# A change to a kernel

A Trainium2 kernel in Tile for eight cores. Each change is traced through the code before it is run; then its result is given, and at the end why.

## The inputs

From the reference program:

~~~python
D_MODEL = 1024
BATCH = 1
SEQ = 512
DEPTH = 2
CHUNK = 64
EPS = 1e-6
POOL_WINDOWS = (2, 4, 8, 16)
POOL_GROUP = D_MODEL // 4
POOL_WIDTH = 4 * POOL_GROUP
SGU_LEN = 128
SGU_HEAD_DIM = 128
SGU_WIDTH = D_MODEL
SGU_HEADS = SGU_WIDTH // SGU_HEAD_DIM
GLA_HEADS = 4
GLA_KW = D_MODEL // 2
GLA_VW = D_MODEL
GLA_DK = GLA_KW // GLA_HEADS
GLA_DV = GLA_VW // GLA_HEADS
GLA_RANK = 16
GLA_TAU = 16.0
SB_HEAD_DIM = 128
SB_WIDTH = D_MODEL
SB_HEADS = SB_WIDTH // SB_HEAD_DIM
SB_QBLOCK = 128
EVEN_SIZES = (POOL_WIDTH, SGU_WIDTH, SGU_WIDTH, POOL_WIDTH + SGU_WIDTH)
ODD_SIZES = (GLA_KW, GLA_KW, GLA_VW, GLA_RANK, SB_WIDTH, SB_WIDTH, SB_WIDTH, GLA_VW + SB_WIDTH)
EVEN_IN = sum(EVEN_SIZES)
ODD_IN = sum(ODD_SIZES)
EVEN_MIX = POOL_WIDTH + SGU_WIDTH
ODD_MIX = GLA_VW + SB_WIDTH
N_EVEN = (DEPTH + 1) // 2
N_ODD = DEPTH // 2
kernel_name = "hybrid_pool_sgu_gla_stickbreak_adaln"
_drawn_inputs = setup_float32
def setup_float32(seed: int = 0) -> dict:
    key = jax.random.key(0)
    ks = jax.random.split(key, 20)
    nrm = lambda k, shape, s: jax.random.normal(k, shape, jnp.float32) * s
    return {
        "x": nrm(ks[0], (BATCH, SEQ, D_MODEL), 1.0),
        "c": nrm(ks[1], (BATCH, D_MODEL), 1.0),
        "ada_w": nrm(ks[2], (DEPTH, D_MODEL, 3 * D_MODEL), 0.5 * D_MODEL ** -0.5),
        "ada_b": nrm(ks[3], (DEPTH, 3 * D_MODEL), 0.02),
        "norm_g": 1.0 + nrm(ks[4], (DEPTH, D_MODEL), 0.05),
        "even_in_w": nrm(ks[5], (N_EVEN, D_MODEL, EVEN_IN), D_MODEL ** -0.5),
        "pool_w": nrm(ks[6], (N_EVEN, 4, POOL_GROUP, POOL_GROUP), POOL_GROUP ** -0.5),
        "pool_scale": 1.0 + nrm(ks[7], (N_EVEN, POOL_WIDTH), 0.1),
        "sgu_norm_g": 1.0 + nrm(ks[8], (N_EVEN, SGU_WIDTH), 0.05),
        "sgu_w": nrm(ks[9], (N_EVEN, SGU_HEADS, SGU_LEN, SGU_LEN), SGU_LEN ** -0.5),
        "sgu_b": 1.0 + nrm(ks[10], (N_EVEN, SGU_HEADS, SGU_LEN), 0.1),
        "even_out_w": nrm(ks[11], (N_EVEN, EVEN_MIX, D_MODEL), EVEN_MIX ** -0.5),
        "odd_in_w": nrm(ks[12], (N_ODD, D_MODEL, ODD_IN), D_MODEL ** -0.5),
        "gla_gate_w": nrm(ks[13], (N_ODD, GLA_RANK, GLA_KW), GLA_RANK ** -0.5),
        "gla_gate_b": nrm(ks[14], (N_ODD, GLA_KW), 0.1),
        "gla_norm_g": 1.0 + nrm(ks[15], (N_ODD, GLA_HEADS, GLA_DV), 0.05),
        "odd_out_w": nrm(ks[16], (N_ODD, ODD_MIX, D_MODEL), ODD_MIX ** -0.5),
        "final_g": 1.0 + nrm(ks[17], (D_MODEL,), 0.05),
    }
def setup_float32(seed=0):
    import zlib
    import numpy as np
    out = dict(_drawn_inputs(seed))
    spreads = {}
    factors = {'pool_scale': 4.38,
     'sgu_norm_g': 8.0,
     'sgu_b': 3.662,
     'gla_gate_b': 8.0,
     'gla_norm_g': 8.0}
    for name, (base, spread) in spreads.items():
        noise = np.random.default_rng([zlib.crc32(name.encode()), seed]).standard_normal(out[name].shape)
        drawn = base * np.exp(spread * noise) if base else spread * noise
        out[name] = __import__('jax').numpy.asarray(drawn.astype(out[name].dtype))
    for name, factor in factors.items():
        out[name] = (out[name] * factor).astype(out[name].dtype)
    return out
def setup_inputs():
    return {k: jnp.asarray(v).astype(jnp.bfloat16) for k, v in setup_float32(0).items()}
~~~

## The kernel

This version passes the check below.

~~~python
from concourse import mybir
import concourse.bass as bass
BF = mybir.dt.bfloat16
F32 = mybir.dt.float32
AF = mybir.ActivationFunctionType
ALU = mybir.AluOpType
RG = [list(range(8))]
H = 2
HS = 512 // H
NT = HS // 128
RW = HS // 8
EPS = 1e-6
ET = mybir.EngineType
def input_shard_spec():
    ax = ("core_a", "core_b", "hbm")
    return {"ada_w": (None, None, ax), "ada_b": (None, ax)}
def kernel(tc, ins, outs):
    nc = tc.nc
    V, A, T, G, S = nc.vector, nc.scalar, nc.tensor, nc.gpsimd, nc.sync
    PS = bass.MemoryType.PSUM
    with (
        tc.sbuf_pool(name="sb", bufs=1) as cp,
        tc.sbuf_pool(name="wk", bufs=2) as wk,
        tc.tile_pool(name="pp", bufs=4, space=PS) as pp,
        tc.tile_pool(name="pz", bufs=4, space=PS) as pz,
        tc.manual_schedule(engines={ET.PE, ET.Activation, ET.DVE, ET.Pool, ET.SP}),
    ):
        def ct(name, shape, dt=BF):
            return cp.tile(shape, dt, name=name)
        def P(shape=(128, 512), dt=F32):
            return pp.tile(list(shape), dt, name="pp")
        def Z(shape=(128, 512), dt=F32):
            return pz.tile(list(shape), dt, name="pz")
        def W(name, shape, dt=BF, bufs=2):
            return wk.tile(list(shape), dt, name=name, bufs=bufs)
        pid = S.partition_id()
        apid = A.partition_id()
        vpid = V.partition_id()
        pg = pid // 2
        ph = pid % 2
        SYNC = mybir.DependencyInfo(mybir.DependencyClass.Sync, mybir.DependencyReason.DATA)
        def load(out, in_, after=None, eng=None):
            d = (eng or S).dma_start(out=out, in_=in_)
            if after is not None:
                tc.add_manual_dep(d.ins, after.ins.name, SYNC, reason="load after send")
            return d
        def w3(ap):
            return ap.rearrange("(k p) c -> p k c", p=128)
        ew = ins["even_in_w"][0]
        ow = ins["odd_in_w"][0]
        xsrc = ins["x"][0]
        cr = ct("cr", [8, 128])
        vr = ct("vr", [30, 128])
        vr2 = ct("vr2", [3, 128])
        adaw = [cp.tile([128, 8, 384], BF, name=f"adaw{l}", tag="adaw") for l in range(2)]
        wav = ct("wav", [128, 8, 384])
        wt0 = [ct(f"wt0{i}", [128, 8, 128]) for i in range(3)]
        sgw = ct("sgw", [128, 128])
        sgb = ct("sgb", [128, 128])
        poolw = ct("poolw", [128, 2, 128])
        wo = [ct(f"wo{l}", [128, 2, 1024]) for l in range(2)]
        xo = ct("xo", [H * RW, 1024])
        glw = ct("glw", [128, 8, 16])
        gw = ct("gw", [17, 128])
        wt1 = {nm: ct("w1" + nm, [128, 8, 128]) for nm in ("gq", "gk", "sk", "sq", "ga", "gb")}
        wvv = ct("wvv", [128, 8, 256])
        W1OFF = dict(gq=(0, pg), gk=(512, pg), sk=(3088, pid), sq=(2064, pid), ga=(5136, pid), gb=(6160, pid))
        def load1(nm, after=None):
            off, reg = W1OFF[nm]
            load(wt1[nm][:], w3(ow[:, bass.ds(reg * 128 + off, 128)]), after)
        def load0(i, after=None):
            load(wt0[i][:], w3(ew[:, bass.ds(pid * 128 + (3072, 4096, 1024)[i], 128)]), after)
        for h in range(H):
            load(xo[h * RW:(h + 1) * RW, :], xsrc[bass.ds(apid * RW + h * HS, RW), :], eng=A)
        A.preload_act_table_set("exp_and_others")
        load(cr[:], ins["c"].rearrange("b (k p) -> (b k) p", p=128))
        load(adaw[0][:], w3(ins["ada_w"][0]))
        load(vr[0:16, :], ins["norm_g"].rearrange("l (k p) -> (l k) p", p=128))
        load(vr[16:22, :], ins["ada_b"].rearrange("l (k p) -> (l k) p", p=128))
        load(vr[22:30, :], ins["final_g"].rearrange("(k p) -> k p", p=128))
        load(wav[:, :, 0:256], w3(ew[:, bass.ds(pg * 256, 256)]))
        def loads_a(after):
            load(wav[:, :, 256:384], w3(ew[:, bass.ds(pid * 128 + 2048, 128)]), after)
            load0(0, after)
            load0(1, after)
            load0(2, after)
        def loads_a2(after):
            load(poolw[:], ins["pool_w"][0].rearrange("g (k p) d -> p (g k) d", p=128)[:, bass.ds(pg * 2, 2), bass.ds(ph * 128, 128)], after)
            load(sgw[:], ins["sgu_w"][0][bass.ds(pid, 1), :, :].rearrange("h t s -> (h t) s"), after)
            load(vr2[0:1, :], ins["pool_scale"][:, bass.ds(pid * 128, 128)], after)
            load(vr2[1:2, :], ins["sgu_norm_g"][:, bass.ds(pid * 128, 128)], after)
            load(vr2[2:3, :], ins["gla_norm_g"][0].rearrange("(o h) v -> o (h v)", o=1)[:, bass.ds(pid * 128, 128)], after)
            load(sgb[:], ins["sgu_b"][0][bass.ds(pid, 1), :].broadcast_to([128, 128]), after)
            load(wo[0][:, 0, :], ins["even_out_w"][0][bass.ds(pid * 128, 128), :], after)
            load(wo[0][:, 1, :], ins["even_out_w"][0][bass.ds(pid * 128 + 1024, 128), :], after)
        def loads_ada1(after):
            load(adaw[1][:], w3(ins["ada_w"][1]), after)
            load(glw[:], w3(ow[:, 2048:2064]), after)
            load(gw[0:16, :], ins["gla_gate_w"][0][:, bass.ds(pg * 128, 128)], after)
            load(gw[16:17, :], ins["gla_gate_b"][:, bass.ds(pg * 128, 128)], after)
        def loads_wvv(after):
            load(wvv[:, :, 0:128], w3(ow[:, bass.ds(pid * 128 + 1024, 128)]), after)
            load(wvv[:, :, 128:256], w3(ow[:, bass.ds(pid * 128 + 4112, 128)]), after)
        def loads_wo1(after):
            load(wo[1][:, 0, :], ins["odd_out_w"][0][bass.ds(pid * 128, 128), :], after)
            load(wo[1][:, 1, :], ins["odd_out_w"][0][bass.ds(pid * 128 + 1024, 128), :], after)
        epsc = ct("epsc", [128, 1], F32)
        V.memset(epsc[:], EPS)
        onec = ct("onec", [128, 1], F32)
        V.memset(onec[:], 1.0)
        onesb = ct("onesb", [128, 128])
        V.memset(onesb[:], 1.0)
        ident = ct("ident", [128, 128])
        G.affine_select(ident[:], onesb[:], [[1, 128]], ALU.is_equal, 0.0, base=0, channel_multiplier=-1)
        up01 = ct("up01", [128, 128])
        G.affine_select(up01[:], onesb[:], [[1, 128]], ALU.is_ge, 0.0, base=0, channel_multiplier=-1)
        st01 = ct("st01", [128, 128])
        attm = ct("attm", [128, 128])
        tri = ct("tri", [128, 128])
        negb = ct("negb", [128, 128])
        negu = ct("negu", [128, 128])
        nego = ct("nego", [128, 128])
        dif = ct("dif", [128, 128], F32)
        tp1 = ct("tp1", [128, 128], F32)
        wtab = ct("wtab", [128, 8], F32)
        wsel = ct("wsel", [128, 1], F32)
        winv = ct("winv", [128, 1], F32)
        cnt = ct("cnt", [128, 128], F32)
        msk = ct("msk", [128, 128], F32)
        bd0 = ct("bd0", [128, 128])
        bd = ct("bd", [128, 128])
        bpv = ct("bpv", [128, 128])
        pt = ct("pt", [8, 8], F32)
        ptb = ct("ptb", [8, 8], F32)
        psel = ct("psel", [8, 128])
        ngw = ct("ngw", [17, 128])
        V.memset(pt[:], 1.0)
        nhalf = ct("nhalf", [128, RW], F32)
        V.memset(nhalf[:], -0.5)
        def const_pool():
            G.iota(dif[:], [[1, 128]], base=0, channel_multiplier=-1, allow_small_or_imprecise_dtypes=True)
            G.iota(tp1[:], [[1, 128]], base=1, channel_multiplier=0, allow_small_or_imprecise_dtypes=True)
            G.affine_select(st01[:], onesb[:], [[1, 128]], ALU.is_gt, 0.0, base=0, channel_multiplier=-1)
            G.affine_select(ptb[:], pt[:], [[-2, 4], [0, 2]], ALU.is_ge, 0.0, base=0, channel_multiplier=1)
            G.affine_select(pt[:], ptb[:], [[2, 4], [0, 2]], ALU.is_ge, 0.0, base=1, channel_multiplier=-1)
        def const_band():
            for g in range(4):
                V.memset(wtab[:, 2 * g:2 * g + 2], float(2 ** (g + 1)))
            V.tensor_copy(out=wsel[:], in_=wtab[:, bass.ds(vpid, 1)])
            V.reciprocal(out=winv[:], in_=wsel[:])
            V.tensor_scalar(out=cnt[:], in0=tp1[:], scalar1=wsel[:], scalar2=None, op0=ALU.min)
            V.reciprocal(out=cnt[:], in_=cnt[:])
            V.scalar_tensor_tensor(out=msk[:], in0=dif[:], scalar=wsel[:], in1=up01[:], op0=ALU.is_lt, op1=ALU.mult)
            V.tensor_tensor(out=cnt[:], in0=msk[:], in1=cnt[:], op=ALU.mult)
            V.tensor_tensor(out=bd0[:], in0=cnt[:], in1=ident[:], op=ALU.subtract)
            V.scalar_tensor_tensor(out=bd[:], in0=msk[:], scalar=winv[:], in1=ident[:], op0=ALU.mult, op1=ALU.subtract)
            V.tensor_scalar(out=dif[:], in0=dif[:], scalar1=128.0, scalar2=wsel[:], op0=ALU.add, op1=ALU.is_lt)
            V.tensor_scalar(out=bpv[:], in0=dif[:], scalar1=winv[:], scalar2=None, op0=ALU.mult)
        def const_l1():
            V.tensor_copy(out=attm[:], in_=up01[:])
            V.memset(attm[0:64, 64:128], 0.0)
            V.tensor_scalar(out=tri[:], in0=attm[:], scalar1=-1.0 / 16.0, scalar2=None, op0=ALU.mult)
            V.tensor_scalar(out=negb[:], in0=st01[:], scalar1=1.0, scalar2=30000.0, op0=ALU.subtract, op1=ALU.mult)
            V.tensor_scalar(out=negu[:], in0=st01[:], scalar1=1.0, scalar2=None, op0=ALU.subtract)
            V.memset(nego[:], -1.0)
            V.tensor_scalar(out=psel[:], in0=onesb[0:8, :], scalar1=pt[:, bass.ds(vpid, 1)], scalar2=None, op0=ALU.mult)
            for h in range(H):
                V.memset(glr[h][:], 1.0)
        FW = 8 * RW
        adas = [ct(f"adas{l}", [128, 3], F32) for l in range(2)]
        adar = [ct(f"adar{l}", [128, 8, 3], F32) for l in range(2)]
        xs_ = [ct(f"xsn{h}", [128, 8, RW]) for h in range(H)]
        xr = [ct(f"xrc{h}", [128, 8, FW]) for h in range(H)]
        ssvs = [ct(f"ssvs{h}", [128, NT], F32) for h in range(H)]
        ssvr = [ct(f"ssvr{h}", [128, 8, NT], F32) for h in range(H)]
        snd = [[cp.tile([128, 8, FW], BF, name=f"snd{l}{h}", tag=f"snd{h}") for h in range(H)] for l in range(2)]
        rcv = [[ct(f"rcv{l}{h}", [128, 8, FW]) for h in range(H)] for l in range(2)]
        hs = [ct(f"hs{h}", [128, FW]) for h in range(H)]
        hr = [ct(f"hr{h}", [128, 8, FW]) for h in range(H)]
        ssgs = [ct(f"ssgs{h}", [1, HS]) for h in range(H)]
        ssgr = [ct(f"ssgr{h}", [8, HS]) for h in range(H)]
        fs = [ct(f"fs{h}", [RW, 1024]) for h in range(H)]
        fr = [ct(f"fr{h}", [RW, 8, 1024]) for h in range(H)]
        glr = [ct(f"glr{h}", [17, HS]) for h in range(H)]
        allr = [t[:] for t in adar + xr + ssvr + rcv[0] + rcv[1] + hr + ssgr + fr]
        with tc.collective(replica_groups=RG, shared_outs=allr, sems=2 + 7 * H) as cc:
            sem_i = [0]
            ev = {}
            def bc(out, in_, repeat=None, rearrange=None):
                s = cc.sems[sem_i[0]]
                sem_i[0] += 1
                kw = dict(repeat=repeat) if repeat else dict(rearrange=rearrange)
                inc = cc.remote_dma_broadcast_einops(out, in_, remote_sem=s, **kw)
                cc.wait_inc(s, inc, acquire=[out])
            def rpow(out, in_, n):
                V.tensor_scalar(out=out, in0=in_, scalar1=n * EPS, scalar2=None, op0=ALU.add)
                p, f = out.shape
                G.tensor_tensor(out=out, in0=out, in1=nhalf[0:p, 0:f], op=ALU.pow)
            def rstd(out, in_, n, tmp, pn=128):
                A.activation(tmp, in_, AF.Ln, scale=1.0 / n, bias=epsc[0:pn, :])
                A.activation(out, tmp, AF.Exp, scale=-0.5)
            vT = ct("vT", [128, 30], F32)
            vT2 = ct("vT2", [128, 3], F32)
            sc = ct("sc", [128, 8])
            Gl = [ct(f"Gl{l}", [128, 8], F32) for l in range(2)]
            gt = [ct(f"gt{l}", [128, 8], F32) for l in range(2)]
            fg = ct("fg", [128, 8], F32)
            def vrows(dst, src, n):
                vps = P((128, n), BF)
                T.transpose(vps[:], src[:], ident[0:n, 0:n])
                V.tensor_copy(out=dst[:], in_=vps[:])
            def ada(l):
                ps = P((128, 4))
                for j in range(3):
                    for k in range(8):
                        T.matmul(ps[:, j:j + 1], adaw[l][:, k, j * 128:(j + 1) * 128], sc[:, k:k + 1], start=(k == 0), stop=(k == 7))
                ev[f"ada{l}"] = V.scalar_tensor_tensor(out=adas[l][:], in0=ps[:, 0:3], scalar=0.5, in1=vT[:, 16 + 3 * l:19 + 3 * l], op0=ALU.mult, op1=ALU.add)
                bc(adar[l][:], adas[l][:], repeat="R p f -> S p R f")
            def afl(l):
                return adar[l][:].rearrange("p r f -> p (r f)")
            def ada_post(l):
                V.scalar_tensor_tensor(out=Gl[l][:], in0=afl(l)[:, 8:16], scalar=1.0, in1=vT[:, 8 * l:8 * l + 8], op0=ALU.add, op1=ALU.mult)
            def gt_post(l):
                V.tensor_scalar(out=gt[l][:], in0=afl(l)[:, 16:24], scalar1=0.5, scalar2=None, op0=ALU.mult)
            hT0 = [ct(f"hT0{h}", [128, 8, HS]) for h in range(H)]
            a_sb = [ct(f"a{t}", [128, 384]) for t in range(4)]
            yT = [[ct(f"yT{l}{h}", [128, 2, HS]) for h in range(H)] for l in range(2)]
            wsT = ct("wsT", [128, 128])
            xoT = ct("xoT", [128, 8, H * RW])
            x1 = [ct(f"x1{h}", [128, 8, RW]) for h in range(H)]
            st0 = {}
            def silu_t(name, ps):
                t = W("sgt", (128, HS), F32)
                A.activation(t[:], ps, AF.Tanh, scale=0.5)
                o = W(name, (128, HS))
                V.scalar_tensor_tensor(out=o[:], in0=t[:], scalar=1.0, in1=ps, op0=ALU.add, op1=ALU.mult)
                return o
            def silu_e(name, ps):
                e = W("sge", (128, HS))
                A.activation(e[:], ps, AF.Exp, scale=-1.0)
                V.tensor_scalar(out=e[:], in0=e[:], scalar1=1e18, scalar2=None, op0=ALU.min)
                l = W("sgl", (128, HS), F32)
                A.activation(l[:], e[:], AF.Ln, bias=onec[:])
                A.activation(e[:], l[:], AF.Exp, scale=-1.0)
                o = W(name, (128, HS))
                V.tensor_tensor(out=o[:], in0=ps, in1=e[:], op=ALU.mult)
                return o
            def sgu_setup():
                ps = P((128, 128), BF)
                T.transpose(ps[:], sgw[:], ident[:])
                V.tensor_tensor(out=wsT[:], in0=ps[:], in1=up01[:], op=ALU.mult)
            def xo_setup():
                ps = P((128, 8, H * RW), BF)
                for k in range(8):
                    T.transpose(ps[:, k, :], xo[:, k * 128:(k + 1) * 128], ident[0:H * RW, 0:H * RW])
                A.copy(out=xoT[:], in_=ps[:])
            def hev(h):
                for k in range(8):
                    src = xr[h][:, :, k * RW:(k + 1) * RW]
                    V.tensor_scalar(out=hT0[h][:, k, :].rearrange("p (r j) -> p r j", j=RW), in0=src, scalar1=Gl[0][:, k:k + 1], scalar2=afl(0)[:, k:k + 1], op0=ALU.mult, op1=ALU.add)
            def va(h, t):
                tt = h * NT + t
                ps = P((128, 384))
                for k in range(8):
                    T.matmul(ps[:], hT0[h][:, k, t * 128:(t + 1) * 128], wav[:, k, :], start=(k == 0), stop=(k == 7))
                vj = W("vj", (128, 128), bufs=1)
                ev[f"ssv{h}"] = A.activation(vj[:], ps[:, 256:384], AF.Square, accum_out=ssvs[h][:, t:t + 1])
                V.tensor_copy(out=a_sb[tt][:], in_=ps[:])
            def ssv_x(h):
                bc(ssvr[h][:], ssvs[h][:], repeat="R p f -> S p R f")
            def p0(h, i):
                ps = P((128, HS))
                for k in range(8):
                    T.matmul(ps[:], wt0[i][:, k, :], hT0[h][:, k, :], start=(k == 0), stop=(k == 7))
                if i < 2:
                    st0[h, i] = silu_t(f"sg0{i}", ps[:])
                else:
                    ug = W("ug", (128, HS))
                    V.tensor_tensor(out=ug[:], in0=ps[:], in1=st0[h, 1][:], op=ALU.mult)
                    st0[h, "ug"] = ug
            def pool(h):
                pT = W("pT", (128, 2, HS))
                ps = P((128, 2, HS))
                for c in range(2):
                    for t in range(NT):
                        tt = h * NT + t
                        o = ps[:, c, t * 128:(t + 1) * 128]
                        T.matmul(o, a_sb[tt][:, c * 128:(c + 1) * 128], (bd0 if tt == 0 else bd)[:], start=True, stop=(tt == 0))
                        if tt:
                            T.matmul(o, a_sb[tt - 1][:, c * 128:(c + 1) * 128], bpv[:], start=False, stop=True)
                A.copy(out=pT[:], in_=ps[:])
                st0[h, "pT"] = pT
            def poolwm(h):
                ps = P((128, HS))
                for c in range(2):
                    T.matmul(ps[:], poolw[:, c, :], st0[h, "pT"][:, c, :], start=(c == 0), stop=(c == 1))
                V.scalar_tensor_tensor(out=yT[0][h][:, 0, :], in0=ps[:], scalar=vT2[:, 0:1], in1=st0[h, 0][:], op0=ALU.mult, op1=ALU.mult)
            def sgu_pre(h):
                sv = W("ssv", (128, NT), F32)
                V.tensor_reduce(out=sv[:], in_=ssvr[h][:].rearrange("p r t -> p t r"), axis=mybir.AxisListType.X, op=ALU.add)
                rs = W("rsv", (128, NT), F32)
                rpow(rs[:], sv[:], 1024)
                st0[h, "rs"] = rs
            def sgu(h):
                ps = P((128, HS))
                rs = st0[h, "rs"]
                for t in range(NT):
                    tt = h * NT + t
                    vh = W("vh", (128, 128))
                    V.tensor_scalar(out=vh[:], in0=a_sb[tt][:, 256:384], scalar1=rs[:, t:t + 1], scalar2=32.0, op0=ALU.mult, op1=ALU.mult)
                    T.matmul(ps[:, t * 128:(t + 1) * 128], vh[:], wsT[:], start=True, stop=True)
                zb = W("zb", (128, HS))
                V.scalar_tensor_tensor(out=zb[:].rearrange("p (t s) -> p t s", t=NT), in0=ps[:].rearrange("p (t s) -> p t s", t=NT), scalar=vT2[:, 1:2], in1=sgb[:].unsqueeze(1).broadcast_to([128, NT, 128]), op0=ALU.mult, op1=ALU.add)
                V.tensor_tensor(out=yT[0][h][:, 1, :], in0=zb[:], in1=st0[h, "ug"][:], op=ALU.mult)
            def oproj(l, h):
                sv = snd[l][h][:].rearrange("p s (k j) -> p s k j", j=RW)
                for k in range(8):
                    g = afl(1)[:, 16 + k:17 + k] if l == 1 else gt[0][:, k:k + 1]
                    ps = P((128, 8, RW))
                    for c in range(2):
                        T.matmul(ps[:], wo[l][:, c, k * 128:(k + 1) * 128], yT[l][h][:, c, :], start=(c == 0), stop=(c == 1))
                    if k % 2 == 1:
                        ev[f"snd{l}{h}"] = V.tensor_scalar(out=sv[:, :, k, :], in0=ps[:], scalar1=g, scalar2=None, op0=ALU.mult)
                    else:
                        A.mul(out=sv[:, :, k, :], in_=ps[:], mul=g)
                bc(rcv[l][h][:], snd[l][h][:], rearrange="R p S f -> S p R f")
            def bck(ap):
                return ap.unsqueeze(2).broadcast_to([128, 8, RW])
            def red_mm(l, h, res):
                ps = P((128, 8, RW))
                T.matmul(ps[:], ident[:], res, start=True, stop=False)
                for r in range(8):
                    T.matmul(ps[:], ident[:], rcv[l][h][:, r, :].rearrange("p (k j) -> p k j", j=RW), start=False, stop=(r == 7))
                return ps
            def red0(h):
                ps = red_mm(0, h, xoT[:, :, h * RW:(h + 1) * RW])
                sq = W("sqx", (128, 8, RW), bufs=1)
                A.activation(sq[:], ps[:], AF.Square)
                xg = W("xg", (128, 8, RW))
                V.tensor_tensor(out=xg[:], in0=ps[:], in1=bck(Gl[1][:]), op=ALU.mult)
                A.copy(out=x1[h][:], in_=ps[:])
                sp = P((128, RW))
                for k in range(8):
                    T.matmul(sp[:], onesb[:], sq[:, k, :], start=(k == 0), stop=(k == 7))
                rs = W("rsx", (128, RW))
                rst = W("rsxt", (128, RW), F32)
                rstd(rs[:], sp[:], 1024, rst[:])
                V.tensor_tensor(out=xg[:], in0=xg[:], in1=rs[:].unsqueeze(1).broadcast_to([128, 8, RW]), op=ALU.mult)
                ev[f"hs{h}"] = V.tensor_tensor(out=hs[h][:].rearrange("p (j k) -> p k j", j=RW), in0=xg[:], in1=bck(afl(1)[:, 0:8]), op=ALU.add)
                bc(hr[h][:], hs[h][:], repeat="R p f -> S p R f")
            vv = [ct(f"vv{t}", [128, 256]) for t in range(4)]
            sqT = ct("sqT", [128, 512])
            skT = ct("skT", [128, 512])
            state = ct("state", [128, 128], F32)
            stb = {}
            s1 = [{} for _ in range(H)]
            def h1(h, k):
                return hr[h][:].rearrange("p r (j k) -> p (r j) k", k=8)[:, :, k]
            def projT(h, w, m=128):
                ps = P((m, HS))
                for k in range(8):
                    T.matmul(ps[:], w[:, k, :], h1(h, k), start=(k == 0), stop=(k == 7))
                return ps
            def gates(h, i):
                s1[h]["g" + "ab"[i]] = silu_e(f"s1{i}{h}", projT(h, wt1["g" + "ab"[i]])[:])
            def skp(h):
                c = slice(h * HS, (h + 1) * HS)
                V.tensor_copy(out=skT[:, c], in_=projT(h, wt1["sk"])[:])
            def sqp(h):
                c = slice(h * HS, (h + 1) * HS)
                A.mul(out=sqT[:, c], in_=projT(h, wt1["sq"])[:], mul=128.0 ** -0.5)
            def glrp(h):
                V.tensor_copy(out=glr[h][0:16, :], in_=projT(h, glw, 16)[:])
            def lpm(h):
                lp = P((128, NT, 128))
                for t in range(NT):
                    T.matmul(lp[:, t, :], glr[h][:, t * 128:(t + 1) * 128], ngw[:], start=True, stop=True)
                e = W("ge", (128, NT, 128))
                A.activation(e[:], lp[:], AF.Exp)
                V.tensor_scalar(out=e[:], in0=e[:], scalar1=1e18, scalar2=None, op0=ALU.min)
                l = W("gl", (128, NT, 128), F32)
                A.activation(l[:], e[:], AF.Ln, bias=onec[:])
                spg = W("spg", (128, NT, 128))
                V.tensor_tensor(out=spg[:], in0=lp[:], in1=l[:], op=ALU.max)
                s1[h]["spg"] = spg
            def bpm(h):
                bp = P((128, HS))
                for t in range(NT):
                    T.matmul(bp[:, t * 128:(t + 1) * 128], s1[h]["spg"][:, t, :], tri[:], start=True, stop=True)
                en = W("en", (128, HS), F32)
                A.activation(en[:], bp[:], AF.Exp, scale=-1.0)
                eb = W("eb", (128, HS), F32)
                A.activation(eb[:], bp[:], AF.Exp)
                s1[h].update(en=en, eb=eb)
            def gkp(h):
                s1[h]["gk"] = projT(h, wt1["gk"])
            def gkv(h):
                ki = W("ki", (128, HS))
                V.tensor_tensor(out=ki[:], in0=s1[h]["gk"][:], in1=s1[h]["en"][:], op=ALU.mult)
                ke = W("ke", (128, HS))
                eb = s1[h]["eb"]
                for c in range(HS // 64):
                    cs = slice(c * 64, (c + 1) * 64)
                    V.tensor_scalar(out=ke[:, cs], in0=ki[:, cs], scalar1=eb[:, c * 64 + 63:c * 64 + 64], scalar2=None, op0=ALU.mult)
                s1[h].update(ki=ki, ke=ke)
            def gqp(h):
                s1[h]["gq"] = projT(h, wt1["gq"])
            def gqv(h):
                qd = W("qd", (128, HS))
                V.scalar_tensor_tensor(out=qd[:], in0=s1[h]["gq"][:], scalar=128.0 ** -0.5, in1=s1[h]["eb"][:], op0=ALU.mult, op1=ALU.mult)
                s1[h]["qd"] = qd
            def vvp(h, t):
                tt = h * NT + t
                ps = P((128, 256))
                for k in range(8):
                    T.matmul(ps[:], h1(h, k)[:, t * 128:(t + 1) * 128], wvv[:, k, :], start=(k == 0), stop=(k == 7))
                A.copy(out=vv[tt][:], in_=ps[:])
            def gla_k(h):
                kp = P((128, NT, 128), BF)
                for t in range(NT):
                    T.transpose(kp[:, t, :], s1[h]["ke"][:, t * 128:(t + 1) * 128], ident[:])
                kes = W("kes", (128, NT, 128))
                A.copy(out=kes[:], in_=kp[:])
                s1[h]["kes"] = kes
            def gla_a(h):
                ki, qd = s1[h]["ki"], s1[h]["qd"]
                ap = P((128, NT, 128))
                for t in range(NT):
                    c = slice(t * 128, (t + 1) * 128)
                    T.matmul(ap[:, t, :], ki[:, c], qd[:, c], start=True, stop=True)
                at = W("at", (128, NT, 128))
                V.tensor_tensor(out=at[:], in0=ap[:], in1=attm[:].unsqueeze(1).broadcast_to([128, NT, 128]), op=ALU.mult)
                s1[h]["at"] = at
            def gla_o(h, t):
                if t == 0:
                    s1[h]["op"] = Z((128, HS))
                op, eb, qd, kes, at = (s1[h][n] for n in ("op", "eb", "qd", "kes", "at"))
                tt = h * NT + t
                c = slice(t * 128, (t + 1) * 128)
                kv = []
                for q in range(2):
                    if tt * 2 + q == 7:
                        continue
                    kvp = P((128, 128))
                    r = slice(q * 64, (q + 1) * 64)
                    T.matmul(kvp[:], kes[r, t, :], vv[tt][r, 0:128], start=True, stop=True)
                    kv.append(kvp)
                T.matmul(op[:, c], vv[tt][:, 0:128], at[:, t, :], start=True, stop=False, skip_group_check=True)
                for q in range(2):
                    n = tt * 2 + q
                    cc_ = slice(t * 128 + q * 64, t * 128 + q * 64 + 64)
                    if n > 0:
                        T.matmul(op[:, cc_], stb[n][:], qd[:, cc_], start=False, stop=(q == 1), skip_group_check=True)
                    if n == 7:
                        continue
                    if n == 0:
                        V.tensor_copy(out=state[:], in_=kv[q][:])
                    else:
                        e = eb[:, t * 128 + q * 64 + 63:t * 128 + q * 64 + 64]
                        V.scalar_tensor_tensor(out=state[:], in0=state[:], scalar=e, in1=kv[q][:], op0=ALU.mult, op1=ALU.add)
                    stb[n + 1] = W("stb", (128, 128))
                    V.tensor_copy(out=stb[n + 1][:], in_=state[:])
            def gla_ss(h):
                so = W("so", (128, HS))
                A.activation(so[:], s1[h]["op"][:], AF.Square)
                sp = P((1, HS))
                T.matmul(sp[:], onesb[:, 0:1], so[:], start=True, stop=True)
                A.copy(out=ssgs[h][:], in_=sp[:])
                bc(ssgr[h][:], ssgs[h][:], repeat="R p f -> S (R p) f")
            def gla_og(h):
                og = W("og", (128, HS))
                V.scalar_tensor_tensor(out=og[:], in0=s1[h]["op"][:], scalar=vT2[:, 2:3], in1=s1[h]["ga"][:], op0=ALU.mult, op1=ALU.mult)
                s1[h]["og"] = og
            def sbz(h):
                t0 = h * HS
                nj = (h + 1) * NT
                s1[h].update(z=[], sp=[], lo=[])
                for j in range(nj):
                    lo = max(0, j * 128 - t0)
                    z = Z((128, HS))[:]
                    T.matmul(z[:, lo:], skT[:, j * 128:(j + 1) * 128], sqT[:, t0 + lo:t0 + HS], start=True, stop=False, skip_group_check=True)
                    s1[h]["z"].append(z)
                    s1[h]["lo"].append(lo)
            def sbsp(h, j):
                t0 = h * HS
                z, lo = s1[h]["z"][j], s1[h]["lo"][j]
                e = W("sbe", (128, HS))
                A.activation(e[:, lo:], z[:, lo:], AF.Exp)
                V.tensor_scalar(out=e[:, lo:], in0=e[:, lo:], scalar1=1e18, scalar2=None, op0=ALU.min)
                l = W("sbl", (128, HS), F32)
                A.activation(l[:, lo:], e[:, lo:], AF.Ln, bias=onec[:])
                sp = W(f"sbp{j}", (128, HS))
                V.tensor_tensor(out=sp[:, lo:], in0=z[:, lo:], in1=l[:, lo:], op=ALU.max)
                if j * 128 >= t0:
                    V.tensor_tensor(out=sp[:, lo:lo + 128], in0=sp[:, lo:lo + 128], in1=st01[:], op=ALU.mult)
                s1[h]["sp"].append(sp)
            def sbcum(h):
                nj = (h + 1) * NT
                los, zs, sps = s1[h]["lo"], s1[h]["z"], s1[h]["sp"]
                for j in reversed(range(nj)):
                    lo = los[j]
                    z = zs[j]
                    if j * 128 >= h * HS:
                        T.matmul(z[:, lo:lo + 128], ident[:], negb[:], start=False, stop=False, skip_group_check=True)
                    for i in range(j + 1, nj):
                        T.matmul(z[:, los[i]:], nego[:], sps[i][:, los[i]:], start=False, stop=False, skip_group_check=True)
                    T.matmul(z[:, lo:], negu[:], sps[j][:, lo:], start=False, stop=True, skip_group_check=True)
            def sbw(h):
                nj = (h + 1) * NT
                s1[h]["w"] = {}
                for j in reversed(range(nj)):
                    lo = s1[h]["lo"][j]
                    w = W(f"sbw{j}", (128, HS))
                    A.activation(w[:, lo:], s1[h]["z"][j][:, lo:], AF.Exp)
                    s1[h]["w"][j] = w
            def sby(h):
                nj = (h + 1) * NT
                y = P((128, HS))
                order = [0] + list(reversed(range(1, nj)))
                for n, j in enumerate(order):
                    lo = s1[h]["lo"][j]
                    T.matmul(y[:, lo:], vv[j][:, 128:256], s1[h]["w"][j][:, lo:], start=(n == 0), stop=(n == nj - 1), skip_group_check=True)
                V.tensor_tensor(out=yT[1][h][:, 1, :], in0=y[:], in1=s1[h]["gb"][:], op=ALU.mult)
            def glafin(h):
                ps = P((128, HS))
                T.matmul(ps[:], psel[:], ssgr[h][:], start=True, stop=True)
                tmp = W("rsgt", (128, HS), F32)
                rs = W("rsg", (128, HS))
                rstd(rs[:], ps[:], 256, tmp[:])
                V.tensor_tensor(out=yT[1][h][:, 0, :], in0=s1[h]["og"][:], in1=rs[:], op=ALU.mult)
            def red1(h):
                ps = red_mm(1, h, x1[h][:])
                sq = W("sqx", (128, 8, RW), bufs=1)
                A.activation(sq[:], ps[:], AF.Square)
                xg = W("xgf", (128, 8, RW))
                V.tensor_tensor(out=xg[:], in0=ps[:], in1=bck(vT[:, 22:30]), op=ALU.mult)
                sp = P((RW, 1))
                for k in range(8):
                    T.matmul(sp[:], sq[:, k, :], onesb[:, 0:1], start=(k == 0), stop=(k == 7))
                rs = W("rsf", (RW, 1), F32)
                rst = W("rsft", (RW, 1), F32)
                rstd(rs[:], sp[:], 1024, rst[:], RW)
                tp = P((RW, 1024), BF)
                for k in range(8):
                    T.transpose(tp[:, k * 128:(k + 1) * 128], xg[:, k, :], ident[:])
                V.tensor_scalar(out=fs[h][:, 0:512], in0=tp[:, 0:512], scalar1=rs[:], scalar2=None, op0=ALU.mult)
                A.mul(out=fs[h][:, 512:1024], in_=tp[:, 512:1024], mul=rs[:])
                bc(fr[h][:], fs[h][:], repeat="R p f -> S p R f")
                S.dma_start(out=outs[0][0][h * HS:(h + 1) * HS, :].rearrange("(r p) f -> p r f", p=RW), in_=fr[h][:])
            cps = P((128, 8), BF)
            T.transpose(cps[:], cr[:], ident[0:8, 0:8])
            th = ct("th", [128, 8], F32)
            A.activation(th[:], cps[:], AF.Tanh, scale=0.5)
            V.scalar_tensor_tensor(out=sc[:], in0=th[:], scalar=1.0, in1=cps[:], op0=ALU.add, op1=ALU.mult)
            NX = H * RW
            sx = ct("sx", [NX, 2], F32)
            xsq = hT0[1][0:NX].rearrange("p k s -> p (k s)")
            xn = ct("xn", [NX, 1024])
            A.activation(xsq[:, 0:512], xo[:, 0:512], AF.Square, accum_out=sx[:, 0:1])
            V.scalar_tensor_tensor(out=xsq[:, 512:1024], in0=xo[:, 512:1024], scalar=1.0, in1=xo[:, 512:1024], op0=ALU.mult, op1=ALU.mult, accum_out=sx[:, 1:2])
            rx = ct("rx", [NX, 1], F32)
            V.tensor_tensor(out=rx[:], in0=sx[:, 0:1], in1=sx[:, 1:2], op=ALU.add)
            rpow(rx[:], rx[:], 1024)
            xps = P((128, 8, NX), BF)
            V.tensor_scalar(out=xn[:], in0=xo[:], scalar1=rx[:], scalar2=32.0, op0=ALU.mult, op1=ALU.mult)
            for k in range(8):
                T.transpose(xps[:, k, :], xn[:, k * 128:(k + 1) * 128], ident[0:NX, 0:NX])
            vrows(vT, vr, 30)
            ev["x0"] = V.tensor_copy(out=xs_[0][:], in_=xps[:, :, 0:RW])
            ada(0)
            bc(xr[0][:], xs_[0][:].rearrange("p k j -> p (k j)"), repeat="R p f -> S p R f")
            loads_a(ev["ada0"])
            const_pool()
            A.copy(out=xs_[1][:], in_=xps[:, :, RW:2 * RW])
            const_band()
            bc(xr[1][:], xs_[1][:].rearrange("p k j -> p (k j)"), repeat="R p f -> S p R f")
            xo_setup()
            ada_post(0)
            hev(0)
            va(0, 0)
            va(0, 1)
            ssv_x(0)
            loads_a2(ev["ssv0"])
            p0(0, 0)
            gt_post(0)
            hev(1)
            p0(0, 1)
            p0(0, 2)
            const_l1()
            pool(0)
            sgu_pre(0)
            va(1, 0)
            sgu_setup()
            vrows(vT2, vr2, 3)
            poolwm(0)
            sgu(0)
            va(1, 1)
            ssv_x(1)
            loads_ada1(ev["ssv1"])
            p0(1, 0)
            oproj(0, 0)
            load1("ga", ev["snd00"])
            load1("gb", ev["snd00"])
            p0(1, 1)
            pool(1)
            p0(1, 2)
            sgu_pre(1)
            poolwm(1)
            sgu(1)
            ada(1)
            V.tensor_scalar(out=ngw[:], in0=gw[:], scalar1=-1.0, scalar2=None, op0=ALU.mult)
            oproj(0, 1)
            load1("sk", ev["snd01"])
            load1("sq", ev["snd01"])
            ada_post(1)
            A.preload_act_table_set("natural_log_exp_and_others")
            red0(0)
            loads_wvv(ev["hs0"])
            load1("gk", ev["hs0"])
            load1("gq", ev["hs0"])
            red0(1)
            loads_wo1(ev["hs1"])
            gates(0, 0)
            gates(0, 1)
            skp(0)
            sqp(0)
            glrp(0)
            sbz(0)
            sbsp(0, 0)
            sbsp(0, 1)
            lpm(0)
            gkp(0)
            vvp(0, 0)
            sbcum(0)
            sbw(0)
            bpm(0)
            gqp(0)
            gkv(0)
            gqv(0)
            vvp(0, 1)
            gla_k(0)
            gla_a(0)
            skp(1)
            sby(0)
            sqp(1)
            gla_o(0, 0)
            gla_o(0, 1)
            gla_ss(0)
            gla_og(0)
            sbz(1)
            sbsp(1, 0)
            glrp(1)
            sbsp(1, 1)
            lpm(1)
            sbsp(1, 2)
            gkp(1)
            sbsp(1, 3)
            vvp(1, 0)
            glafin(0)
            bpm(1)
            vvp(1, 1)
            oproj(1, 0)
            gqp(1)
            gkv(1)
            gqv(1)
            sbcum(1)
            sbw(1)
            gates(1, 0)
            gla_k(1)
            gla_a(1)
            gla_o(1, 0)
            gla_o(1, 1)
            gla_ss(1)
            gates(1, 1)
            gla_og(1)
            sby(1)
            red1(0)
            glafin(1)
            oproj(1, 1)
            red1(1)
~~~

## The check

Each version is built for the chip and then run in the instruction-level simulator with its race detector on. The run must end, and the outputs must be finite and agree with the reference within bounds. A version can fail by a data race, a semaphore race, a deadlock, NaN or inf, wrong values, a read of memory that it has not written, or a refusal by the build. The simulator fills memory that was never written with NaN and refuses most reads of bytes that still belong to an earlier tile. Tile gives a tile its slot at its first write; tiles of one tag take their slots in the order in which the code first writes them, while other ready work may be reordered; a deadlock over slots is found when the kernel is built. The race detector takes semaphore waits and drains, with what follows from them, as order. Queue order serves between TensorE's matmuls and transposes, except in the row-tile case below; on another engine it does not order a compute instruction's write after an earlier compute instruction's read, whatever the distance. It also counts as data races, when nothing orders them, two engines on one PSUM bank and 32-partition quadrant, reads included; two matmuls from different row tiles of one tiling mode into one bank and quadrant; and two Pool instructions in which different Q7 cores both read or both write the same 16 partitions, the cores being counted from each operand's start partition. A wait on an engine's compute instruction covers its earlier compute instructions. Most reads of SBUF or PSUM bytes last written under another tensor's name are refused, padding included.

## Change 1, to the kernel above

~~~diff
--- before.py
+++ after.py
@@ -33,9 +33,18 @@
             return pz.tile(list(shape), dt, name="pz")
         def W(name, shape, dt=BF, bufs=2):
             return wk.tile(list(shape), dt, name=name, bufs=bufs)
+        cr = ct("cr", [8, 128])
+        vr = ct("vr", [30, 128])
+        adaw = [cp.tile([128, 8, 384], BF, name=f"adaw{l}", tag="adaw") for l in range(2)]
+        aw0 = ins["ada_w"][0].rearrange("(k p) c -> p k c", p=128)
+        S.dma_start(out=cr[:], in_=ins["c"].rearrange("b (k p) -> (b k) p", p=128))
+        S.dma_start(out=adaw[0][:, 0:4, :], in_=aw0[:, 0:4, :])
+        S.dma_start(out=vr[0:16, :], in_=ins["norm_g"].rearrange("l (k p) -> (l k) p", p=128))
+        S.dma_start(out=vr[16:22, :], in_=ins["ada_b"].rearrange("l (k p) -> (l k) p", p=128))
+        S.dma_start(out=vr[22:30, :], in_=ins["final_g"].rearrange("(k p) -> k p", p=128))
+        S.dma_start(out=adaw[0][:, 4:8, :], in_=aw0[:, 4:8, :])
+        apid = A.partition_id()
         pid = S.partition_id()
-        apid = A.partition_id()
-        vpid = V.partition_id()
         pg = pid // 2
         ph = pid % 2
         SYNC = mybir.DependencyInfo(mybir.DependencyClass.Sync, mybir.DependencyReason.DATA)
@@ -49,10 +58,7 @@
         ew = ins["even_in_w"][0]
         ow = ins["odd_in_w"][0]
         xsrc = ins["x"][0]
-        cr = ct("cr", [8, 128])
-        vr = ct("vr", [30, 128])
         vr2 = ct("vr2", [3, 128])
-        adaw = [cp.tile([128, 8, 384], BF, name=f"adaw{l}", tag="adaw") for l in range(2)]
         wav = ct("wav", [128, 8, 384])
         wt0 = [ct(f"wt0{i}", [128, 8, 128]) for i in range(3)]
         sgw = ct("sgw", [128, 128])
@@ -70,14 +76,8 @@
             load(wt1[nm][:], w3(ow[:, bass.ds(reg * 128 + off, 128)]), after)
         def load0(i, after=None):
             load(wt0[i][:], w3(ew[:, bass.ds(pid * 128 + (3072, 4096, 1024)[i], 128)]), after)
-        for h in range(H):
-            load(xo[h * RW:(h + 1) * RW, :], xsrc[bass.ds(apid * RW + h * HS, RW), :], eng=A)
+        load(xo[:].rearrange("(h j) f -> h j f", h=H), xsrc.rearrange("(h s) f -> h s f", h=H)[:, bass.ds(apid * RW, RW), :], eng=A)
         A.preload_act_table_set("exp_and_others")
-        load(cr[:], ins["c"].rearrange("b (k p) -> (b k) p", p=128))
-        load(adaw[0][:], w3(ins["ada_w"][0]))
-        load(vr[0:16, :], ins["norm_g"].rearrange("l (k p) -> (l k) p", p=128))
-        load(vr[16:22, :], ins["ada_b"].rearrange("l (k p) -> (l k) p", p=128))
-        load(vr[22:30, :], ins["final_g"].rearrange("(k p) -> k p", p=128))
         load(wav[:, :, 0:256], w3(ew[:, bass.ds(pg * 256, 256)]))
         def loads_a(after):
             load(wav[:, :, 256:384], w3(ew[:, bass.ds(pid * 128 + 2048, 128)]), after)
@@ -137,6 +137,9 @@
         V.memset(pt[:], 1.0)
         nhalf = ct("nhalf", [128, RW], F32)
         V.memset(nhalf[:], -0.5)
+        wtmp = ct("wtmp", [128, 512])
+        V.memset(wtmp[:], 0.0)
+        vpid = V.partition_id()
         def const_pool():
             G.iota(dif[:], [[1, 128]], base=0, channel_multiplier=-1, allow_small_or_imprecise_dtypes=True)
             G.iota(tp1[:], [[1, 128]], base=1, channel_multiplier=0, allow_small_or_imprecise_dtypes=True)
@@ -148,6 +151,7 @@
                 V.memset(wtab[:, 2 * g:2 * g + 2], float(2 ** (g + 1)))
             V.tensor_copy(out=wsel[:], in_=wtab[:, bass.ds(vpid, 1)])
             V.reciprocal(out=winv[:], in_=wsel[:])
+        def const_band2():
             V.tensor_scalar(out=cnt[:], in0=tp1[:], scalar1=wsel[:], scalar2=None, op0=ALU.min)
             V.reciprocal(out=cnt[:], in_=cnt[:])
             V.scalar_tensor_tensor(out=msk[:], in0=dif[:], scalar=wsel[:], in1=up01[:], op0=ALU.is_lt, op1=ALU.mult)
@@ -169,7 +173,7 @@
         FW = 8 * RW
         adas = [ct(f"adas{l}", [128, 3], F32) for l in range(2)]
         adar = [ct(f"adar{l}", [128, 8, 3], F32) for l in range(2)]
-        xs_ = [ct(f"xsn{h}", [128, 8, RW]) for h in range(H)]
+        xs_ = [ct(f"xsn{h}", [128, FW]) for h in range(H)]
         xr = [ct(f"xrc{h}", [128, 8, FW]) for h in range(H)]
         ssvs = [ct(f"ssvs{h}", [128, NT], F32) for h in range(H)]
         ssvr = [ct(f"ssvr{h}", [128, 8, NT], F32) for h in range(H)]
@@ -222,7 +226,6 @@
                 V.scalar_tensor_tensor(out=Gl[l][:], in0=afl(l)[:, 8:16], scalar=1.0, in1=vT[:, 8 * l:8 * l + 8], op0=ALU.add, op1=ALU.mult)
             def gt_post(l):
                 V.tensor_scalar(out=gt[l][:], in0=afl(l)[:, 16:24], scalar1=0.5, scalar2=None, op0=ALU.mult)
-            hT0 = [ct(f"hT0{h}", [128, 8, HS]) for h in range(H)]
             a_sb = [ct(f"a{t}", [128, 384]) for t in range(4)]
             yT = [[ct(f"yT{l}{h}", [128, 2, HS]) for h in range(H)] for l in range(2)]
             wsT = ct("wsT", [128, 128])
@@ -254,15 +257,13 @@
                 for k in range(8):
                     T.transpose(ps[:, k, :], xo[:, k * 128:(k + 1) * 128], ident[0:H * RW, 0:H * RW])
                 A.copy(out=xoT[:], in_=ps[:])
-            def hev(h):
-                for k in range(8):
-                    src = xr[h][:, :, k * RW:(k + 1) * RW]
-                    V.tensor_scalar(out=hT0[h][:, k, :].rearrange("p (r j) -> p r j", j=RW), in0=src, scalar1=Gl[0][:, k:k + 1], scalar2=afl(0)[:, k:k + 1], op0=ALU.mult, op1=ALU.add)
+            def h0(h, k):
+                return xr[h][:].rearrange("p r (j k) -> p (r j) k", k=8)[:, :, k]
             def va(h, t):
                 tt = h * NT + t
                 ps = P((128, 384))
                 for k in range(8):
-                    T.matmul(ps[:], hT0[h][:, k, t * 128:(t + 1) * 128], wav[:, k, :], start=(k == 0), stop=(k == 7))
+                    T.matmul(ps[:], h0(h, k)[:, t * 128:(t + 1) * 128], wav[:, k, :], start=(k == 0), stop=(k == 7))
                 vj = W("vj", (128, 128), bufs=1)
                 ev[f"ssv{h}"] = A.activation(vj[:], ps[:, 256:384], AF.Square, accum_out=ssvs[h][:, t:t + 1])
                 V.tensor_copy(out=a_sb[tt][:], in_=ps[:])
@@ -271,7 +272,7 @@
             def p0(h, i):
                 ps = P((128, HS))
                 for k in range(8):
-                    T.matmul(ps[:], wt0[i][:, k, :], hT0[h][:, k, :], start=(k == 0), stop=(k == 7))
+                    T.matmul(ps[:], wt0[i][:, k, :], h0(h, k), start=(k == 0), stop=(k == 7))
                 if i < 2:
                     st0[h, i] = silu_t(f"sg0{i}", ps[:])
                 else:
@@ -547,67 +548,70 @@
                 A.mul(out=fs[h][:, 512:1024], in_=tp[:, 512:1024], mul=rs[:])
                 bc(fr[h][:], fs[h][:], repeat="R p f -> S p R f")
                 S.dma_start(out=outs[0][0][h * HS:(h + 1) * HS, :].rearrange("(r p) f -> p r f", p=RW), in_=fr[h][:])
+            NX = H * RW
+            sx = ct("sx", [NX, 2], F32)
+            xsq = ct("xsq", [NX, 1024])
+            xn = ct("xn", [NX, 1024])
+            rx = ct("rx", [NX, 1], F32)
+            th = ct("th", [128, 8], F32)
+            const_pool()
             cps = P((128, 8), BF)
             T.transpose(cps[:], cr[:], ident[0:8, 0:8])
-            th = ct("th", [128, 8], F32)
             A.activation(th[:], cps[:], AF.Tanh, scale=0.5)
             V.scalar_tensor_tensor(out=sc[:], in0=th[:], scalar=1.0, in1=cps[:], op0=ALU.add, op1=ALU.mult)
-            NX = H * RW
-            sx = ct("sx", [NX, 2], F32)
-            xsq = hT0[1][0:NX].rearrange("p k s -> p (k s)")
-            xn = ct("xn", [NX, 1024])
+            const_l1()
+            const_band()
             A.activation(xsq[:, 0:512], xo[:, 0:512], AF.Square, accum_out=sx[:, 0:1])
             V.scalar_tensor_tensor(out=xsq[:, 512:1024], in0=xo[:, 512:1024], scalar=1.0, in1=xo[:, 512:1024], op0=ALU.mult, op1=ALU.mult, accum_out=sx[:, 1:2])
-            rx = ct("rx", [NX, 1], F32)
-            V.tensor_tensor(out=rx[:], in0=sx[:, 0:1], in1=sx[:, 1:2], op=ALU.add)
-            rpow(rx[:], rx[:], 1024)
+            vrows(vT, vr, 30)
+            V.scalar_tensor_tensor(out=rx[:], in0=sx[:, 0:1], scalar=1024 * EPS, in1=sx[:, 1:2], op0=ALU.add, op1=ALU.add)
+            G.tensor_tensor(out=rx[:], in0=rx[:], in1=nhalf[0:NX, 0:1], op=ALU.pow)
+            ada(0)
             xps = P((128, 8, NX), BF)
             V.tensor_scalar(out=xn[:], in0=xo[:], scalar1=rx[:], scalar2=32.0, op0=ALU.mult, op1=ALU.mult)
             for k in range(8):
                 T.transpose(xps[:, k, :], xn[:, k * 128:(k + 1) * 128], ident[0:NX, 0:NX])
-            vrows(vT, vr, 30)
-            ev["x0"] = V.tensor_copy(out=xs_[0][:], in_=xps[:, :, 0:RW])
-            ada(0)
-            bc(xr[0][:], xs_[0][:].rearrange("p k j -> p (k j)"), repeat="R p f -> S p R f")
-            loads_a(ev["ada0"])
-            const_pool()
-            A.copy(out=xs_[1][:], in_=xps[:, :, RW:2 * RW])
-            const_band()
-            bc(xr[1][:], xs_[1][:].rearrange("p k j -> p (k j)"), repeat="R p f -> S p R f")
             xo_setup()
+            const_band2()
             ada_post(0)
-            hev(0)
+            for h in range(H):
+                xg0 = W("xg", (128, 8, RW))
+                V.tensor_tensor(out=xg0[:], in0=xps[:, :, h * RW:(h + 1) * RW], in1=bck(Gl[0][:]), op=ALU.mult)
+                ev[f"x{h}"] = V.tensor_tensor(out=xs_[h][:].rearrange("p (j k) -> p k j", j=RW), in0=xg0[:], in1=bck(afl(0)[:, 0:8]), op=ALU.add)
+                bc(xr[h][:], xs_[h][:], repeat="R p f -> S p R f")
+            loads_a(ev["x0"])
+            wps = P()
+            for i in range(16):
+                T.matmul(wps[:], onesb[:], wtmp[:], start=True, stop=True)
+            gt_post(0)
             va(0, 0)
             va(0, 1)
             ssv_x(0)
             loads_a2(ev["ssv0"])
             p0(0, 0)
-            gt_post(0)
-            hev(1)
             p0(0, 1)
             p0(0, 2)
-            const_l1()
             pool(0)
             sgu_pre(0)
             va(1, 0)
             sgu_setup()
             vrows(vT2, vr2, 3)
             poolwm(0)
-            sgu(0)
             va(1, 1)
             ssv_x(1)
             loads_ada1(ev["ssv1"])
+            sgu(0)
             p0(1, 0)
             oproj(0, 0)
             load1("ga", ev["snd00"])
             load1("gb", ev["snd00"])
             p0(1, 1)
             pool(1)
+            sgu_pre(1)
             p0(1, 2)
-            sgu_pre(1)
             poolwm(1)
+            ada(1)
             sgu(1)
-            ada(1)
             V.tensor_scalar(out=ngw[:], in0=gw[:], scalar1=-1.0, scalar2=None, op0=ALU.mult)
             oproj(0, 1)
             load1("sk", ev["snd01"])
~~~

### Trace

1. Hunks in order.
- `cr`, `vr`, `adaw` and their SP loads move to the top. `adaw[0]` loads as k 0:4 and 4:8, and `vpid` moves down.
- `xo` loads with one DMA, through a split view, instead of two.
- `wtmp` [128,512] is added. `const_band` splits and gains `const_band2`.
- `xs_` becomes [128,256]. `hT0` and `hev` go, and `h0` reads `xr` directly.
- `xsq` gets its own tile. `rx` folds the epsilon add.
- Both halves are modulated before broadcast, through tag `xg`. `wps` takes 16 dummy matmuls in tag `pp`.
- - `gt_post`, `const_l1`, `sgu`, `sgu_pre` and `ada(1)` calls move.

2. Early loads. `cr`, `vr` and `adaw[0]` are allocated under the same names as before. The two halves of `adaw[0]` cover k = 0..3 and 4..7 of 8, each row being 384 wide. `ada(0)` reads k = 0..7, so every byte is written, and Tile supplies waits on both DMAs. `vr` rows 0:16, 16:22 and 22:30 fill 30. `load1` and `load0` still find `pid`, which is set before `pg`. `vpid` is bound before any call of `const_band` or `const_l1`.

3. The merged `xo` load. Row h*32+j must get x row h*256 + apid*32 + j. The source view is `"(h s) f -> h s f"` with h=2 and s=256, sliced at apid*32 for 32 rows. h=0, j=0 gives row apid*32, and h=1, j=31 gives 256+apid*32+31. The pairing is right and stays within 512 rows.

4. The destination of that load. Does `xo[:].rearrange("(h j) f -> h j f", h=H)` leave a non-leading dim that steps partitions? As written it is [32 rows, 2], [1 row, 32], [1, 1024]. The Trainium skill's DMA page warns that an SBUF-side pattern whose later dim steps whole partitions builds but mis-addresses on the chip, the partition coming from dim 0 only. Taken literally, partitions 0 and 32 alone would be written, past their 2 KiB rows, and `A.activation(xsq[:, 0:512], xo[:, 0:512], ...)` would read unwritten rows.

5. A refinement of step 4. The page's example `(k p) f -> p k f` permutes the partitions and cannot fold. Here the step of h, 32 rows, equals 32 times the step of j, so the two dims fold exactly to [1 row, 64], and 64 rows times 1024 elements pair with the source in flat order. Whether the instruction carries the folded or the split form is decided by lowering that is not printed. Under flat addressing or after folding, all 64 rows are written correctly. This stays open as the main risk.

6. Statistics. `rx` = (s0 + 1024*EPS) + s1, then pow with `nhalf[0:64, 0:1]` = -0.5. `xn` = xo * rx * 32, and 32 = sqrt(1024), so this is the earlier value. The pow is on Pool with SBUF operands only. `sx` columns 0 and 1 are written by ACT and DVE accumulators before the read.

7. Modulation. `in0=xps[:, :, h*32:(h+1)*32]` is bf16 PSUM, [128,8,32]. `bck(Gl[0][:])` is [128,8,32] in SBUF, so there is one PSUM input. The second op adds `bck(afl(0)[:, 0:8])` and writes `"p (j k) -> p k j"` with j=32, so element (k,j) lands at j*8+k. `h0` reads `"p r (j k) -> p (r j) k"` with k=8: r step 256 = 32*8, so r and j fold, giving 256 columns with step 8. Core r, j, k match: token r*32+j, channel k*128+p. This equals the old `hev` result apart from one more bf16 rounding.

8. Is `Gl[0]` ready? `ada_post(0)` precedes the loop and reads `adar[0]`, which `bc` acquires in `ada(0)`, and `vT`, written by `vrows(vT, vr, 30)` before `ada(0)`. `xr` still receives [128,256] per rank into [128,8,256]. The broadcast order is ada0, xr0, xr1, ssv0, ssv1, snd00, ada1, snd01, then the rest: 2+7*2 = 16 uses of 16 semaphores. The order is the same on every core.

9. PSUM slots in `pp`, four of them: cps 0, vps 1, ada 2, xps 3, xo_setup 0, wps 1, va(0,0) 2. Slot 3 needs the DVE reads of `xps`. These wait only on `ada_post`, whose inputs come from `ada(0)`, earlier on PE. `va(0,0)` waits for `xr[0]`, which comes from those same DVE ops. No edge runs back to a later PE instruction, so no cycle forms. `wps` is 512 fp32, one bank, each matmul `start=True`. Nothing reads it, and its operands `onesb` and `wtmp` are memset first.

10. Moved constants. `const_pool` writes `dif`, `tp1`, `st01`, `ptb` and `pt` on Pool. `const_l1` reads `st01` and `pt` afterwards, and `const_band` then reads `wtab`. `const_band2` overwrites `dif` only after `msk` reads it. `glr[h]` is memset before `glrp` writes rows 0:16. `bd`, `bd0` and `bpv` exist before `pool(0)`.

11. Moved calls. `ssv_x(1)` and the loads behind `ev["ssv1"]` now precede `sgu(0)`, whose inputs `rs`, `ug`, `wsT` and `vT2` are already produced. `sgu_pre(1)` follows `ssv_x(1)`. `ada(1)` before `sgu(1)` waits for `adaw[1]`, whose slot frees after `ada(0)` and whose load hangs on `va(1,1)`, earlier. `gt_post(0)` precedes `oproj(0, 0)`.

12. SP loads. `loads_a(ev["x0"])` is issued after both `xr` broadcasts in code order, and its loads wait on a DVE op that depends only on the ada exchange. That exchange needs `adaw[0]`, `cr` and `vr`, all issued earlier, so no core holds another through these loads.

13. Tag `xg`: two tiles in the loop, two in `red0`, bufs=2, all [128,8,32] bf16. The loop's tiles are last read by the second DVE op of each trip, well before `red0`. In SBUF two `hT0` tiles (8 KiB) go, while `xsq` (2 KiB) and `wtmp` (1 KiB) arrive, a net release.

14. Weighing. Values, slots, semaphores and producers all trace through. The riskiest new access is the split-partition `xo` destination; it folds exactly to 64 consecutive rows, which is what makes correct data likely. If the split form is kept and addressed by dim 0 alone, the first failure would be the read of unwritten `xo` rows. The forecast is a pass, held with moderate confidence.

Verdict before the run: it passes the check (chance of passing: 60 in 100).

### Result

The version read memory that it had not written, or went out of bounds.

~~~text
concourse.bass_interp.WorkerFailure: Worker process crashed during simulation: 1 (exit code 1), 2 (exit code 1), 3 (exit code 1), 4 (exit code 1), 5 (exit code 1), 6 (exit code 1), 7 (exit code 1), 8 (exit code 1)
Worker 1 raised ValueError: xo_132: access pattern [[32768, 2], [1, 32768]] at element offset 0, with 2-byte elements, spans bytes [0, 65536) of each partition, counted from the tensor's first byte there, but the tensor's bytes there are [0, 2048). On trn2 a run past the end does not wrap into the next partition: it lands on whatever is allocated after the tensor in the same one. Keep the access inside the tensor, or allocate one tensor that covers the whole range
(The other workers' errors are in this exception's `raised`, and on stderr.)
~~~

## Trying a fix

Steps 4 and 5 left this open. The message settles it for step 4: `xo_132` carries [[32768, 2], [1, 32768]], where 32768 = 32 rows of 1024 elements, so only dim 0's two partitions would be addressed, each for 65536 bytes against a row of 2048. A repair must give each half its own destination whose dim 0 steps one row, as the two replaced loads did.

~~~diff
--- before.py
+++ after.py
@@ -77,5 +77,6 @@
         def load0(i, after=None):
             load(wt0[i][:], w3(ew[:, bass.ds(pid * 128 + (3072, 4096, 1024)[i], 128)]), after)
-        load(xo[:].rearrange("(h j) f -> h j f", h=H), xsrc.rearrange("(h s) f -> h s f", h=H)[:, bass.ds(apid * RW, RW), :], eng=A)
+        for h in range(H):
+            load(xo[h * RW:(h + 1) * RW, :], xsrc[bass.ds(apid * RW + h * HS, RW), :], eng=A)
         A.preload_act_table_set("exp_and_others")
         load(wav[:, :, 0:256], w3(ew[:, bass.ds(pg * 256, 256)]))
~~~

Each load now writes 32 consecutive partitions of 2048 bytes, rows 0:32 and 32:64, so all 64 rows are filled and none is overrun. The other SBUF-side DMA operands keep partitions in dim 0. The main risk is a second fault that the early stop hid, in the strided `h0` operand, the reordered slots or the rounding added before the broadcast. The traced order shows none, so a pass is likely. Chance of passing: 85 in 100.

The patched version passed the check.

The pass shows that the two row-range loads suffice and that the check finds no second fault behind the first; the patched version was not run on a chip. The patch cures the fault. It gives up one small part of the change, the single DMA for `xo`, and keeps the early loads, the modulation before the broadcast, `wtmp` and the moved calls. The try's "must" is stricter than the rule, which asks that no later dim of the destination step to another partition; it does not ask for one destination per half.

## Why change 1 failed

The deciding rules stand in the Trainium skill's DMA page: an SBUF operand takes its partition from dim 0 only, and a run past the tensor's end stays in the same partition. The later dims fold: j and f together are contiguous in flat elements, so h alone was left as the partition dim. Before the change, each load wrote `xo[h * RW:(h + 1) * RW, :]`, whose dim 0 steps one row.

On a chip, by the DMA page's measurement, the merged load would overwrite whatever lies after `xo` in partitions 0 and 32 and leave the other rows unloaded, so the harm is real.

The trace in hindsight. Step 4 asked the right question and worked out that only partitions 0 and 32 would be written. Step 5 then set it aside: "the two dims fold exactly to [1 row, 64]". It left the lowering open, but leaned on a merge of h with j that keeps one row per partition. Nothing printed supports that merge, and the fold that occurred joined j with f instead. The skill's rule is stated for any non-leading dim that steps whole partitions; it exempts no view whose flat addresses happen to be consecutive. The view as written has dim 0 of size 2, which was enough to forecast an access out of bounds.

Step 3's row pairing is right for the DRAM source, but it does not show where the rows land in SBUF. Step 14 took step 5's fold as the ground for a pass. Step 14 also misplaced the first failure: the load itself was refused, not a later read of unwritten `xo` rows. Steps 9 and 12 say "only" too freely: the DVE ops behind `ev["x0"]` also read `xps`, so they wait for its transposes and, through `xn`, for the `xo` load. Those transposes come earlier on PE and that load is on the ACT queue, so the finding of no cycle stands.

Steps 7 and 8 hold on the modulated layout and the 16 broadcasts, and the patched version keeps those lines.

To carry over. When an SBUF operand is viewed through a `rearrange` that splits the partition dim, as when DMAs into row ranges are merged, read the partitions from dim 0 alone and treat every later dim as bytes in that partition; consecutive flat addresses do not excuse the split.
